# A change to a kernel

A Trainium2 kernel in Tile for eight cores. Each change is traced through the code before it is run; then its result is given, and at the end why.

## The inputs

From the reference program:

~~~python
D_MODEL = 2048
BATCH = 1
SEQ = 128
DEPTH = 1
DEC_BATCH = 1
DEC_SEQ = 512
PAST_LEN = 256
GRID_W = 64
N_HEADS_A = 8
HEAD_K = 128
HEAD_V = 128
WIDTH_A = N_HEADS_A * HEAD_V
N_GROUPS_B = 8
GROUP_C = 128
WIDTH_B = N_GROUPS_B * GROUP_C
MIX_WIDTH = WIDTH_A + WIDTH_B
SGU_CHUNK = 128
DELTA_CHUNK = 64
SHORT_CONV = 5
FFN_CONV = 3
D_FF = 5632
N_MOD = 6
EPS = 1e-6
QK_WIDTH = N_HEADS_A * HEAD_K
QKV_WIDTH = 2 * QK_WIDTH + WIDTH_A
IN_OFFSETS = (QKV_WIDTH, QKV_WIDTH + WIDTH_A, QKV_WIDTH + WIDTH_A + 2 * N_HEADS_A,
              QKV_WIDTH + WIDTH_A + 4 * N_HEADS_A, QKV_WIDTH + WIDTH_A + 4 * N_HEADS_A + WIDTH_B)
P_IN = QKV_WIDTH + WIDTH_A + 4 * N_HEADS_A + 2 * WIDTH_B
kernel_name = "hybrid_gdn_gmlp_flow_step"
_first_inputs = setup_float32
_narrow_inputs = setup_float32
~~~

The reference program's inputs, by name, type and shape, before any split over the cores:

~~~text
x_prompt: bfloat16 [1, 128, 2048]
x_sample: bfloat16 [1, 512, 2048]
state_fwd: bfloat16 [1, 1, 8, 128, 128]
state_bwd: bfloat16 [1, 1, 8, 128, 128]
c: bfloat16 [1, 2048]
c_ctx: bfloat16 [2048]
w_ada: bfloat16 [1, 2048, 12288]
b_ada: bfloat16 [1, 12288]
norm1_w: bfloat16 [1, 2048]
w_in: bfloat16 [1, 2048, 6176]
conv_a_w: bfloat16 [1, 1, 5, 3072]
a_log: bfloat16 [1, 2, 8]
dt_bias: bfloat16 [1, 2, 8]
gdn_norm_w: bfloat16 [1, 128]
sgu_norm_w: bfloat16 [1, 1024]
sgu_w: bfloat16 [1, 8, 128, 128]
sgu_b: bfloat16 [1, 8, 128]
w_out: bfloat16 [1, 2048, 2048]
norm2_w: bfloat16 [1, 2048]
w_up: bfloat16 [1, 2048, 11264]
ffn_conv_w: bfloat16 [1, 3, 3, 11264]
ffn_conv_b: bfloat16 [1, 11264]
w_down: bfloat16 [1, 5632, 2048]
final_norm_w: bfloat16 [2048]
~~~

## The kernel

This version passes the check below. Parts that the changes do not touch are left out, as marked.

~~~python
import ml_dtypes
import numpy as np
import concourse.bass as bass
from concourse import mybir
F32 = mybir.dt.float32
BF = mybir.dt.bfloat16
A = mybir.AluOpType
AF = mybir.ActivationFunctionType
AX = mybir.AxisListType.X
SP = {mybir.EngineType.SP}
ALLC = ("core_a", "core_b", "hbm")
GROUPS = [list(range(8))]
D = 2048
KT = 16
EPS = 1e-6
FF = 704
LEVELS = (1, 2, 4, 8, 16, 32, 64)
def input_shard_spec():
    return {
        "c": (None, ALLC),
        "c_ctx": (ALLC,),
        "w_ada": (None, ALLC, None),
# ... lines 23 to 36 left out
    ident = (p == f).astype(np.float32)
# ... lines 38 to 59 left out
def kernel(tc, ins, outs):
    nc = tc.nc
    te, ve, se, po, sy = nc.tensor, nc.vector, nc.scalar, nc.gpsimd, nc.sync
    def exchange(out, src, stream=None, **pat):
        with tc.collective(replica_groups=GROUPS, shared_outs=[out], sems=1, stream=stream) as cc:
            (recv,) = cc.sems
            inc = cc.remote_dma_broadcast_einops(out, src, remote_sem=recv, **pat)
            cc.wait_inc(recv, inc, acquire=[out])
    def gather(out, src, pattern="R p f -> S p R f", stream=None):
        exchange(out, src, stream, repeat=pattern)
    def alltoall(out, src, pattern="R p S f -> S p R f", stream=None):
        exchange(out, src, stream, rearrange=pattern)
    pid = nc.partition_id()
# ... lines 73 to 76 left out
    per = per_cm.__enter__()
# ... lines 78 to 81 left out
    def at(kb, shape, dt, name, bufs=1):
        return bg.tile(shape, dt, name=name, offset=int(kb * 1024), bufs=bufs)
    def bank(tag="f", dt=F32):
        return psp.tile([128, 512 if dt == F32 else 1024], dt, name="ps_" + tag, tag=tag)
    ca = per.tile([128, 256], BF, name="ca")
    sy.dma_start(out=ca[:], in_=ca_d[:, :])
    ident, ones = ca[:, 0:128], ca[:, 128:256]
    stA, stB, stC, stD = (per.tile([128, 128], BF, name="st" + n) for n in "ABCD")
    for st_ in (stB, stA, stD, stC):
        ve.memset(st_[:], 0.0)
    def rows(ap):
        return ap.rearrange("(a p) -> a p", p=128)
    se.dma_start(out=stB[0:2, :], in_=rows(ins["c_ctx"][:]))
    se.dma_start(out=stB[2:4, :], in_=rows(ins["c"][0, :]))
    se.dma_start(out=stA[0:96, :], in_=rows(ins["b_ada"][0, :]))
    se.dma_start(out=stA[96:112, :], in_=rows(ins["norm1_w"][0, :]))
    se.dma_start(out=stA[112:114, :], in_=rows(ins["norm2_w"][0, :]))
    se.dma_start(out=stA[114:116, :], in_=rows(ins["final_norm_w"][:]))
# ... lines 100 to 104 left out
    wab = per.tile([128, KT, 32], BF, name="wab")
    NCB = 256 + 512 + 7 * 128
    cb = per.tile([128, NCB], BF, name="cb")
# ... lines 108 to 110 left out
    adb = per.tile([128, 2, 2], BF, name="adb")
# ... lines 112 to 114 left out
    st0 = per.tile([128, 2, 128], BF, name="st0")
    sguw = per.tile([128, 128], BF, name="sguw")
    sgub = per.tile([1, 128], BF, name="sgub")
    snw = per.tile([128, 128], BF, name="snw")
    xo = per.tile([128, 5, 256], BF, name="xo")
    ada2 = [at(56 + 8 * q, [128, 2, 2048], BF, f"ada2_{q}") for q in range(4)]
    wo = at(100, [128, KT, 256], BF, "wo")
    def load_x(i):
        sy.dma_start(out=xt[i][:], in_=ins["x_prompt"][0] if i == 0 else ins["x_sample"][0, (i - 1) * 128 : i * 128, :])
    def load_w(dst, col):
        sy.dma_start(out=dst, in_=w_in[:, :, bass.ds(col + pid * 128, 128)])
    mhalf = per.tile([128, 1], F32, name="mhalf")
    po.memset(mhalf[:], -0.5)
    def rsqrt(out, src):
        po.tensor_tensor(out, src, mhalf[0 : out.shape[0], :].to_broadcast([out.shape[0], out.shape[-1]]), op=A.pow)
    with tc.manual_schedule(engines=SP):
# ... lines 131 to 137 left out
    csil = per.tile([128, 2, 2], BF, name="csil")
# ... lines 139 to 141 left out
    colA = per.tile([128, 128], F32, name="colA")
    mods = per.tile([128, 96, 2], F32, name="mods")
    def ada_mm(wtile, lo, n, pm):
        for t in range(n):
            for k in range(2):
                te.matmul(
                    pm[:, (lo + t) * 2 : (lo + t) * 2 + 2],
                    lhsT=wtile[:, k, t * 128 : (t + 1) * 128],
                    rhs=csil[:, k, :],
                    start=k == 0,
                    stop=k == 1,
                )
    def mod_sum(lo, n, rec):
        o = mods[:, lo : lo + n].rearrange("p t v -> p (t v)")
        ve.tensor_reduce(o, rec.rearrange("p r f -> p f r"), axis=AX, op=A.add)
        ve.tensor_tensor(
            mods[:, lo : lo + n],
            mods[:, lo : lo + n],
            colA[:, lo : lo + n].unsqueeze(2).to_broadcast([128, n, 2]),
            op=A.add,
        )
    ssx = per.tile([128, 6], F32, name="ssx")
    rsx = per.tile([128, 6], F32, name="rsx")
    hT = at(0, [128, KT, 640], BF, "hT")
    hflat = hT[:].rearrange("p k t -> p (k t)")
    def ss_act(i, a, b, c):
        se.activation(hflat[:, i * D + a : i * D + b], xt[i][:, a:b], AF.Square, accum_out=ssx[:, c : c + 1])
    def ss_dve(i, a, b, c):
        ve.scalar_tensor_tensor(
            hflat[:, i * D + a : i * D + b], xt[i][:, a:b], 1.0, xt[i][:, a:b], A.mult, A.mult, accum_out=ssx[:, c : c + 1]
        )
    def rstd_x(i):
        ve.tensor_scalar(rsx[:, i : i + 1], ssx[:, i : i + 1], 1.0 / D, EPS, A.mult, A.add)
        rsqrt(rsx[:, i : i + 1], rsx[:, i : i + 1])
    def scale_x(i):
        ve.tensor_scalar(xt[i][:], xt[i][:], rsx[:, i : i + 1], None, A.mult)
    first = per.tile([1, 1], BF, name="first")
    a1 = per.tile([128, 16, 2], F32, name="a1")
# ... lines 180 to 210 left out
        sy.dma_start(out=wab[:], in_=w_in[:, :, 4096:4128])
        sy.dma_start(out=cb[:], in_=cb_d[:, :])
        sy.dma_start(out=adb[:, 0, :], in_=ins["a_log"][0].rearrange("d h -> (d h)").partition_broadcast(128))
        sy.dma_start(out=adb[:, 1, :], in_=ins["dt_bias"][0].rearrange("d h -> (d h)").partition_broadcast(128))
# ... lines 215 to 218 left out
        sy.dma_start(out=stD[15:16, :], in_=ins["gdn_norm_w"][:, :])
# ... lines 220 to 223 left out
        sy.dma_start(out=snw[:], in_=ins["sgu_norm_w"][0].partition_broadcast(128))
        sy.dma_start(out=sguw[:], in_=ins["sgu_w"][0, 0])
        sy.dma_start(out=sgub[:], in_=ins["sgu_b"][0])
# ... lines 227 to 229 left out
        sy.dma_start(out=st0[:, 0, :], in_=ins["state_fwd"][0, 0, 0])
        sy.dma_start(out=st0[:, 1, :], in_=ins["state_bwd"][0, 0, 0])
# ... lines 232 to 234 left out
        sy.dma_start(out=xo[:, 0, :], in_=ins["x_prompt"][0, :, bass.ds(pid * 256, 256)])
# ... lines 236 to 246 left out
        sy.dma_start(out=stC[90:99, h * 64 : h * 64 + 64], in_=fcw[:, bass.ds(base + 640 + pid * FF, 64)])
# ... lines 248 to 266 left out
    CH = (1, 4, 2, 3, 0)
    GR = ((0, 2), (2, 4), (4, 5))
# ... lines 269 to 272 left out
    ZT = []
# ... lines 274 to 284 left out
    zm = per.tile([128, 7, 2, 128], BF, name="zm")
    wabs = per.tile([128, KT, 4], BF, name="wabs")
# ... lines 287 to 299 left out
    abt = per.tile([128, 5, 4], F32, name="abt")
    ve.tensor_copy(abt[:].rearrange("p c q -> p (c q)"), pab[:, 0:20])
    def small(name, dt=F32, shape=(128, 5, 2)):
        return per.tile(list(shape), dt, name=name)
# ... lines 304 to 335 left out
    E = per.tile([128, 5, 4, 128], BF, name="E")
# ... lines 337 to 359 left out
    colB = per.tile([128, 16], F32, name="colB")
# ... lines 361 to 369 left out
    def project(w, evac_s, evac_p):
        ps_, pp_ = bank("f"), bank("f")
        for k in range(KT):
            te.matmul(ps_[:], lhsT=w[:, k, :], rhs=hT[:, k, 128:640], start=k == 0, stop=k == KT - 1)
        for k in range(KT):
            te.matmul(pp_[:, 0:128], lhsT=w[:, k, :], rhs=hT[:, k, 0:128], start=k == 0, stop=k == KT - 1)
        evac_s(ps_[:])
        evac_p(pp_[:, 0:128])
    def conv_in(j):
        project(
            wq[:, j],
            lambda p: se.copy(xpad[:, j, 134:646], p),
            lambda p: ve.tensor_copy(xpad[:, j, 2:130], p),
        )
    def conv5(dst, i, j):
        off = 0 if i == 0 else 132 + (i - 1) * 128
        for s in range(5):
            te.matmul(
                dst, lhsT=xpad[:, j, off + s : off + s + 128], rhs=dconv[:, j * 5 + s, :], start=s == 0, stop=s == 4
            )
# ... lines 390 to 402 left out
    XX = at(47.5, [128, 5, 2, 256], BF, "XX")
    kqT = at(52.5, [128, 5, 256], BF, "kqT")
    ssq, rqk = small("ssq"), small("rqk")
    jk = per.tile([128, 128], BF, name="jk")
# ... lines 407 to 432 left out
    def ATt(i, d):
        return E[:, i, 2 * d, :]
# ... lines 435 to 441 left out
    conv5(pc[:, 0:128], 0, 2)
    se.activation(vv[:, 0], pc[:, 0:128], AF.Silu)
    pm2 = bank("f")
    for q in range(4):
        ada_mm(ada2[q], q * 16, 16, pm2)
    m2 = per.tile([128, 128], F32, name="m2")
    ve.tensor_copy(m2[:], pm2[:, 0:128])
    mr2 = at(90, [128, 8, 128], F32, "mr2")
    gather(mr2[:], m2[:])
    mod_sum(32, 64, mr2[:])
    mo = per.tile([128, 4, 2, 2], F32, name="mo")
    ve.tensor_copy(mo[:], mods[:, 32:96].rearrange("p (m t) v -> p m t v", m=4)[:, :, bass.ds(pid * 2, 2), :])
    a2 = per.tile([128, 2, 2], F32, name="a2")
    ve.scalar_tensor_tensor(
        a2[:], mo[:, 2], 1.0, colA[:, 112:114].unsqueeze(2).to_broadcast([128, 2, 2]), A.add, A.mult
    )
    wup = at(56, [128, KT, 1408], BF, "wup")
# ... lines 459 to 461 left out
        sy.dma_start(out=wup[:, :, h * 640 : h * 640 + 640], in_=wup_src[:, :, bass.ds(base + pid * FF, 640)])
# ... lines 463 to 465 left out
    def cols(ap, m, par):
        return ap.rearrange("p (b t m) -> p b t m", t=2, m=m)[:, :, par, :]
    def cols2(ap, m, par):
        return ap.rearrange("p d (b t m) -> p d b t m", t=2, m=m)[:, :, :, par, :]
    def compact(ap, m):
        return ap.rearrange("p d (b m) -> p d b m", m=m)
    for li, m in enumerate(LEVELS):
        last = m == 64
        for g, (lo, hi) in enumerate(GR):
# ... lines 475 to 477 left out
            for c in range(lo, hi):
                for d in range(2):
                    par = 1 - d
                    q = 2 * (c - lo) + d
                    te.matmul(
                        p1[:, q * 64 : q * 64 + 64],
                        lhsT=Lt[:, CH[c], d, :],
                        rhs=cols(XX[:, c, d, par * 128 : par * 128 + 128], m, par),
                        start=True,
                        stop=True,
                    )
            ve.tensor_tensor(
# ... lines 490 to 494 left out
            XS = XX[:, lo:hi].rearrange("p c d (s f) -> p (c d) s f", s=2)
            p2 = bank("g")
            if last:
                x0, x1_ = XX[:, lo:hi, 1, 0:64], XX[:, lo:hi, 0, 192:256]
                nn = (nq // 2) * 64
                te.matmul(p2[:, 0:nn], lhsT=ident, rhs=x0, start=True, stop=False)
                for c in range(lo, hi):
                    q = 2 * (c - lo)
                    o = (c - lo) * 64
                    te.matmul(
                        p1[:, 256 + o : 320 + o], lhsT=XX[:, c, 0, 0:128], rhs=z[:, q, 64:128], start=True, stop=True
                    )
                    te.matmul(
# ... lines 508 to 513 left out
                ve.tensor_tensor(x1_, x1_, p1[:, 256 : 256 + nn].rearrange("p (c m) -> p c m", m=64), op=A.add)
                se.copy(x0, p2[:, 0:nn].rearrange("p (c m) -> p c m", m=64))
                continue
            x0, x1_ = cols2(XS[:, :, 0, :], m, 0), cols2(XS[:, :, 1, :], m, 1)
            te.matmul(p2[:, 0 : nq * 64], lhsT=ident, rhs=x0, start=True, stop=False)
            for c in range(lo, hi):
                q = 2 * (c - lo)
                zf, zb = z[:, q, 0:128], z[:, q + 1, m : m + 128]
                Xf, Xb = XX[:, c, 0, 0:128], XX[:, c, 1, 128:256]
                o = q * 64
                te.matmul(p1[:, 256 + o : 320 + o], lhsT=Xf, rhs=cols(zf, m, 1), start=True, stop=True)
                te.matmul(p1[:, 320 + o : 384 + o], lhsT=zb, rhs=cols(Xb, m, 1), start=True, stop=True)
                te.matmul(p2[:, o : o + 64], lhsT=zf, rhs=cols(Xf, m, 0), start=False, stop=False)
                te.matmul(p2[:, o + 64 : o + 128], lhsT=Xb, rhs=cols(zb, m, 0), start=False, stop=c == hi - 1)
            ve.tensor_tensor(
                x1_, x1_, compact(p1[:, 256 : 256 + nq * 64].rearrange("p (q t) -> p q t", t=64), m), op=A.add
            )
            se.copy(x0, compact(p2[:, 0 : nq * 64].rearrange("p (q t) -> p q t", t=64), m))
        if li == 0:
            kdec = at(136, [128, 5, 2, 128], BF, "kdec")
# ... lines 534 to 536 left out
            for i in CH:
                for d in range(2):
                    if i > 0:
                        po.tensor_scalar(kbg[:, i, d, :], kn[:, i, :], beg[:, i, d : d + 1], 0.0, A.mult, A.add)
                        po.tensor_scalar(qdec[:, i, d, :], qn[:, i, :], egc[:, i, d : d + 1], 0.0, A.mult, A.add)
                    po.tensor_scalar(vb[:, i, d, :], vv[:, i, :], beta[:, i, d : d + 1], 0.0, A.mult, A.add)
                    po.tensor_scalar(kdec[:, i, d, :], kn[:, i, :], kdx[:, i, d : d + 1], 0.0, A.mult, A.add)
                if i > 0:
                    pQ = bank("g", BF)
                    for d in range(2):
                        te.transpose(pQ[:, d * 128 : d * 128 + 128], qdec[:, i, d, :], ident)
                    se.copy(qdT[:, i].rearrange("p d t -> p (d t)"), pQ[:, 0:256])
    def XT(i, d):
        return XX[:, CH.index(i), d, (1 - d) * 128 : (1 - d) * 128 + 128]
    for i in CH[:4]:
        pw = bank("g")
        for d in range(2):
            te.matmul(pw[:, d * 128 : d * 128 + 128], lhsT=kbg[:, i, d, :], rhs=XT(i, d), start=True, stop=True)
        se.mul(nwT[:, i].rearrange("p d t -> p (d t)"), pw[:, 0:256], -1.0)
    vn = at(52.5, [128, 5, 2, 128], BF, "vn")
    Sb = per.tile([128, 2, 4, 128], BF, name="Sb")
    Sf = at(55, [128, 2, 128], F32, "Sf")
    for s in range(4):
        for d in range(2):
            i = 1 + s if d == 0 else 4 - s
            sb = st0[:, d, :] if s == 0 else Sb[:, d, s, :]
            sf = st0[:, d, :] if s == 0 else Sf[:, d, :]
            pv = bank("g")
            te.matmul(pv[:, 0:128], lhsT=XT(i, d), rhs=vb[:, i, d, :], start=True, stop=False)
            te.matmul(pv[:, 0:128], lhsT=nwT[:, i, d, :], rhs=sb, start=False, stop=True)
            if d == 0:
                ve.tensor_copy(vn[:, i, d, :], pv[:, 0:128])
            else:
                se.copy(vn[:, i, d, :], pv[:, 0:128])
            if s < 3:
                te.matmul(pv[:, 128:256], lhsT=kdec[:, i, d, :], rhs=vn[:, i, d, :], start=True, stop=True)
                ve.scalar_tensor_tensor(
                    Sb[:, d, s + 1, :], sf, egl[:, i, d : d + 1], pv[:, 128:256], A.mult, A.add
                )
                ve.scalar_tensor_tensor(Sf[:, d, :], sf, egl[:, i, d : d + 1], pv[:, 128:256], A.mult, A.add)
    sto = per.tile([128, 2, 128], BF, name="sto")
    for d in range(2):
        pv = bank("g")
        te.matmul(pv[:, 0:128], lhsT=XT(0, d), rhs=vb[:, 0, d, :], start=True, stop=True)
        ve.tensor_copy(vn[:, 0, d, :], pv[:, 0:128])
        te.matmul(pv[:, 128:256], lhsT=kdec[:, 0, d, :], rhs=vn[:, 0, d, :], start=True, stop=True)
        se.copy(sto[:, d, :], pv[:, 128:256])
    def tokmajor(w, dst, func):
        ps_, pp_ = bank("f"), bank("f")
        for i in (1, 2, 3, 4, 0):
            o = pp_[:, 0:128] if i == 0 else ps_[:, (i - 1) * 128 : i * 128]
            for k in range(KT):
                te.matmul(
                    o, lhsT=hT[:, k, i * 128 : (i + 1) * 128], rhs=w[:, k, :], start=k == 0, stop=k == KT - 1
                )
        se.activation(dst[:, 1:5].rearrange("p c e -> p (c e)"), ps_[:], func)
        se.activation(dst[:, 0], pp_[:, 0:128], func)
    gsv = at(149, [128, 5, 128], BF, "gsv")
    uT = at(150.25, [128, 640], BF, "uT")
    sg = per.tile([128, 5, 128], BF, name="sg")
    tokmajor(wt[:, 0], gsv, AF.Gelu_apprx_tanh)
    sst = per.tile([128, 5], F32, name="sst")
    for i in range(5):
        ve.scalar_tensor_tensor(jk[:], gsv[:, i, :], 1.0, gsv[:, i, :], A.mult, A.mult, accum_out=sst[:, i : i + 1])
    ssr = per.tile([128, 8, 5], F32, name="ssr")
    gather(ssr[:], sst[:], stream="s")
    project(
        wu,
        lambda p: se.activation(uT[:, 128:640], p, AF.Gelu_apprx_tanh),
        lambda p: se.activation(uT[:, 0:128], p, AF.Gelu_apprx_tanh),
    )
    tokmajor(wt[:, 1], sg, AF.Silu)
    rsv = per.tile([128, 5], F32, name="rsv")
    ve.tensor_reduce(rsv[:], ssr[:].rearrange("p r f -> p f r"), axis=AX, op=A.add)
    ve.tensor_scalar(rsv[:], rsv[:], 1.0 / 1024, EPS, A.mult, A.add)
    rsqrt(rsv[:], rsv[:])
    pw_ = bank("f", BF)
    te.transpose(pw_[:, 0:128], sguw[:], ident)
    swT = per.tile([128, 128], BF, name="swT")
    ve.tensor_copy(swT[:], pw_[:, 0:128])
    obT = per.tile([128, 640], BF, name="obT")
    svn = at(152.75, [128, 5, 128], BF, "svn")
    pmx, pmp = bank("f"), bank("f")
    for i in range(5):
        ve.scalar_tensor_tensor(svn[:, i, :], gsv[:, i, :], rsv[:, i : i + 1], snw[:], A.mult, A.mult)
        o = pmp[:, 0:128] if i == 0 else pmx[:, (i - 1) * 128 : i * 128]
        te.matmul(o, lhsT=svn[:, i, :], rhs=swT[:], start=True, stop=False)
        te.matmul(o, lhsT=ones[0:1, :], rhs=sgub[:], start=False, stop=True)
    ve.tensor_tensor(obT[:, 128:640], pmx[:], uT[:, 128:640], op=A.mult)
    ve.tensor_tensor(obT[:, 0:128], pmp[:, 0:128], uT[:, 0:128], op=A.mult)
    obg = at(0, [128, 8, 640], BF, "obg")
    gather(obg[:], obT[:])
    pC_ = bank("f", BF)
    te.transpose(pC_[:, 0:128], stC[:], ident)
    colC = per.tile([128, 110], F32, name="colC")
    ve.tensor_copy(colC[:], pC_[:, 0:110])
    dgp = at(24, [128, 11, 9, 32], BF, "dgp")
    i32 = per.tile([128, 32], BF, name="i32")
    for q in range(4):
        ve.tensor_copy(i32[32 * q : 32 * q + 32, :], ident[32 * q : 32 * q + 32, 32 * q : 32 * q + 32])
    for ct in range(11):
        if ct < 10:
            w_ = colC[:, 0:90].rearrange("p (h t c) -> p h t c", h=2, c=5)[:, ct // 5, :, ct % 5]
        else:
            w_ = colC[:, 90:99]
        ve.tensor_tensor(
            dgp[:, ct],
            i32[:].unsqueeze(1).to_broadcast([128, 9, 32]),
            w_.unsqueeze(2).to_broadcast([128, 9, 32]),
# ... lines 646 to 648 left out
    for t in range(2):
        px = bank("f", BF)
        for i in range(5):
            te.transpose(px[:, i * 128 : (i + 1) * 128], xo[:, i, t * 128 : (t + 1) * 128], ident)
        ve.tensor_copy(xoT[:, t, :], px[:, 0:640])
    xres = at(32, [128, 2, 640], F32, "xres")
    SEG = ((0, 0, 128), (1, 128, 640))
    for t in range(2):
# ... lines 657 to 664 left out
        ve.scalar_tensor_tensor(
            xres[:, t, 128:640], ps_[:], mo[:, 0, t, 1:2], xoT[:, t, 128:640], A.mult, A.add
        )
        ve.scalar_tensor_tensor(
            xres[:, t, 0:128], pp_[:, 0:128], mo[:, 0, t, 0:1], xoT[:, t, 0:128], A.mult, A.add
        )
    sso = per.tile([128, 5], F32, name="sso")
    rso = per.tile([128, 5], F32, name="rso")
    oaS = [per.tile([128, n], BF, name=f"oaS{n}") for n in (384, 256)]
    oaG = [at(10, [128, 8, 384], BF, "oaG0"), at(16, [128, 8, 256], BF, "oaG1")]
    og = per.tile([128, 5, 128], BF, name="og")
    def out_set(chunks, lo, dst):
        po_, pto = bank("g"), bank("g", BF)
        hi = lo + len(chunks)
        for c, i in enumerate(chunks):
            o = po_[:, c * 128 : (c + 1) * 128]
            n = 0
            for d in range(2):
                s = i - 1 if d == 0 else 4 - i
                if i > 0:
                    sb = st0[:, d, :] if s == 0 else Sb[:, d, s, :]
                    te.matmul(o, lhsT=qdT[:, i, d, :], rhs=sb, start=n == 0, stop=False)
                    n += 1
                te.matmul(o, lhsT=ATt(i, d), rhs=vn[:, i, d, :], start=n == 0, stop=d == 1)
                n += 1
            se.activation(jk[:], o, AF.Square, accum_out=sso[:, lo + c : lo + c + 1])
        ve.tensor_scalar(rso[:, lo:hi], sso[:, lo:hi], 1.0 / 128, EPS, A.mult, A.add)
        rsqrt(rso[:, lo:hi], rso[:, lo:hi])
        for c, i in enumerate(chunks):
            ve.scalar_tensor_tensor(
                og[:, lo + c, :], po_[:, c * 128 : (c + 1) * 128], rso[:, lo + c : lo + c + 1], sg[:, i, :], A.mult, A.mult
            )
            te.transpose(pto[:, c * 128 : (c + 1) * 128], og[:, lo + c, :], ident)
        ve.tensor_scalar(dst, pto[:, 0 : len(chunks) * 128], colB[:, 15:16], None, A.mult)
    idf = per.tile([128, 128], F32, name="idf")
    ve.tensor_copy(idf[:], ident)
    out_set((0, 2, 3), 0, oaS[0][:])
    gather(oaG[0][:], oaS[0][:])
    out_set((1, 4), 3, oaS[1][:])
    gather(oaG[1][:], oaS[1][:], stream="b")
    x1 = at(37, [128, 2, 640], F32, "x1")
    SETS = (
        (384, ((0, 128, 0, 0), (256, 256, 128, 1))),
        (256, ((128, 128, 0, 1), (512, 128, 128, 1))),
    )
    xm = [per.tile([128, 2, 386], BF, name="xmA"), per.tile([128, 2, 256], BF, name="xmB")]
    ve.tensor_copy(xm[0][:, :, 384:386], mo[:, 1])
    h2 = [at(108, [128, 8, 2, 386], BF, "h2A"), at(120.5, [128, 8, 2, 256], BF, "h2B")]
    rsB = [at(52.5, [128, 384], F32, "rsA"), at(54, [128, 256], F32, "rsBB")]
    for si in range(2):
        N, segs = SETS[si]
        sq = at((146.5, 148)[si], [128, 2, N], BF, f"sq{si}")
        for t in range(2):
            pb = bank("f")
            for r in range(8):
                te.matmul(
                    pb[:, 0:N], lhsT=wo[:, r, t * 128 : (t + 1) * 128], rhs=oaG[si][:, r, :], start=r == 0, stop=r == 7
                )
            for c0, n, o, v in segs:
                ve.scalar_tensor_tensor(
                    x1[:, t, c0 : c0 + n],
                    pb[:, o : o + n],
                    mo[:, 0, t, v : v + 1],
                    xres[:, t, c0 : c0 + n],
                    A.mult,
                    A.add,
                )
                ve.tensor_scalar(xm[si][:, t, o : o + n], x1[:, t, c0 : c0 + n], a2[:, t, v : v + 1], None, A.mult)
                se.activation(sq[:, t, o : o + n], x1[:, t, c0 : c0 + n], AF.Square)
        gather(h2[si][:].rearrange("p r t f -> p r (t f)"), xm[si][:].rearrange("p t f -> p (t f)"), stream=(None, "b")[si])
        nt = N // 128
        pss = bank("g")
        for c in range(nt):
            for t in range(2):
                te.matmul(
                    pss[:, c : c + 1],
                    lhsT=sq[:, t, c * 128 : (c + 1) * 128],
                    rhs=ones[:, 0:1],
                    start=t == 0,
                    stop=t == 1,
                )
        ssl = per.tile([128, nt], F32, name=f"ssl{si}")
        se.copy(ssl[:], pss[:, 0:nt])
        ssg = per.tile([128, 8, nt], F32, name=f"ssg{si}")
        gather(ssg[:], ssl[:], stream="s")
        rsl = per.tile([128, nt], F32, name=f"rsl{si}")
        ve.tensor_reduce(rsl[:], ssg[:].rearrange("p r f -> p f r"), axis=AX, op=A.add)
        ve.tensor_scalar(rsl[:], rsl[:], 1.0 / D, EPS, A.mult, A.add)
        rsqrt(rsl[:], rsl[:])
        pbc = bank("g")
        for c in range(nt):
            te.matmul(
                pbc[:, c * 128 : (c + 1) * 128],
                lhsT=rsl[:, c : c + 1].to_broadcast([128, 128]),
                rhs=idf[:],
                start=True,
                stop=True,
            )
        ve.tensor_copy(rsB[si][:], pbc[:, 0:N])
    str_ = at(149, [128, 8, 256], BF, "str")
    gather(str_[:], sto[:].rearrange("p d e -> p (d e)"), stream="s")
    for d in range(2):
        sy.dma_start(out=outs[2 + d][0, 0].rearrange("h k e -> k h e"), in_=str_[:, :, d * 128 : d * 128 + 128])
    wdn = at(0, [128, 6, D], BF, "wdn")
    wd = ins["w_down"][0]
    for i in range(4):
        for j in range(4):
            sy.dma_start(
                out=wdn[32 * j : 32 * j + 32, i, :], in_=wd[128 * j + 32 * i : 128 * j + 32 * i + 32, :]
            )
    for n, b in enumerate((0, 1, 2, 4)):
        sy.dma_start(out=wdn[32 * n : 32 * n + 32, 4, :], in_=wd[512 + 32 * b : 544 + 32 * b, :])
    for n, b in enumerate((3, 5)):
        sy.dma_start(out=wdn[32 * n : 32 * n + 32, 5, :], in_=wd[512 + 32 * b : 544 + 32 * b, :])
    PADW = 660 + 130
    pads = at(129, [128, 11, PADW], BF, "pads")
    ve.memset(pads[:, :, 0:66], 0.0)
    ve.memset(pads[:, :, 594:661], 0.0)
    ve.memset(pads[:, :, 789:790], 0.0)
    ve.memset(pads[:, :, 65:659].rearrange("p c (r f) -> p c r f", f=66)[:, :, :, 0:2], 0.0)
    biasC = per.tile([128, 11, 2], F32, name="biasC")
    def pgrid(ct):
        return pads[:, ct, 0:660].rearrange("p (r f) -> p r f", r=10)
    ORDER = (4, 9, 10, 0, 1, 2, 3, 5, 6, 7, 8)
    def up(si, ct):
        N = SETS[si][0]
        M = 386 if si == 0 else 256
        ps_ = bank("f" if ct % 2 else "g")
        for k in range(KT):
            te.matmul(
                ps_[:, 0:M],
                lhsT=wup[:, k, ct * 128 : (ct + 1) * 128],
                rhs=h2[si][:, k // 2, k % 2, :],
                start=k == 0,
                stop=k == KT - 1,
            )
        if si == 0:
            ve.tensor_copy(biasC[:, ct, :], ps_[:, 384:386])
        ts = bg_ts(si)
        ve.tensor_tensor(ts[:, 0:N], ps_[:, 0:N], rsB[si][:], op=A.mult)
        g = pgrid(ct)
        if si == 0:
            se.activation(pads[:, ct, 661:789], ts[:, 0:128], AF.Identity, bias=biasC[:, ct, 0:1])
            se.activation(
                g[:, 3:7, 1:65],
                ts[:, 128:384].rearrange("p (r f) -> p r f", r=4),
                AF.Identity,
                bias=biasC[:, ct, 1:2],
            )
        else:
            for h in range(2):
                se.activation(
                    g[:, 1 + 6 * h : 3 + 6 * h, 1:65],
                    ts[:, h * 128 : h * 128 + 128].rearrange("p (r f) -> p r f", r=2),
                    AF.Identity,
                    bias=biasC[:, ct, 1:2],
                )
    cnt = [0, 0]
    def bg_ts(si):
        cnt[0] += 1
        return at(100 + 1.5 * (cnt[0] % 4), [128, 384], F32, f"ts{cnt[0]}")
    for ct in ORDER:
        up(0, ct)
    actT = at(45, [128, 6, 640], BF, "actT")
    def conv(blocks):
        pcs = [bank("f") for _ in range(4)]
        order = [(i, cg, ct) for i in range(4) for cg, ct in blocks[i]]
        for tap in range(9):
            dy, dx = tap // 3, tap % 3
            for i, cg, ct in order:
                r = slice(32 * i, 32 * i + 32)
                te.matmul(
                    pcs[i][32 * cg : 32 * cg + 32, :],
                    lhsT=dgp[r, ct, tap, :],
                    rhs=pgrid(ct)[r, dy : dy + 8, dx : dx + 64],
                    start=tap == 0,
                    stop=tap == 8,
                    tile_position=(32 * i, 32 * cg),
                    skip_group_check=True,
                )
        pcp = [bank("g") for _ in range(4)]
        for tap in range(3):
            for i, cg, ct in order:
                r = slice(32 * i, 32 * i + 32)
                te.matmul(
                    pcp[i][32 * cg : 32 * cg + 32, 0:128],
                    lhsT=dgp[r, ct, 3 + tap, :],
                    rhs=pads[r, ct, 660 + tap : 788 + tap],
                    start=tap == 0,
                    stop=tap == 2,
                    tile_position=(32 * i, 32 * cg),
                    skip_group_check=True,
                )
        return pcs, pcp
    def bcol(blocks, name):
        b = per.tile([128, 4], F32, name=name)
        for i in range(4):
            for cg, ct in blocks[i]:
                ve.tensor_copy(
                    b[32 * cg : 32 * cg + 32, i : i + 1], colC[32 * i : 32 * i + 32, 99 + ct : 100 + ct]
                )
        return b
    TAIL = (
        ((0, 4), (1, 10), (2, 9)),
        ((0, 4), (1, 10), (2, 9)),
        ((0, 4), (2, 9), (3, 10)),
        ((0, 4), (2, 9), (3, 10)),
    )
    GATE = tuple(tuple((j, j) for j in range(4)) for _ in range(4))
    VAL = tuple(tuple((j, 5 + j) for j in range(4)) for _ in range(4))
    bT, bG, bV = bcol(TAIL, "bT"), bcol(GATE, "bG"), bcol(VAL, "bV")
    def segs(pcs, pcp, i):
        return ((pcs[i][:, 0:512], 128, 640), (pcp[i][:, 0:128], 0, 128))
    def tail():
        pcs, pcp = conv(TAIL)
        gtl = at(115.5, [128, 2, 640], BF, "gtl")
        for i in range(4):
            for src, a, b in segs(pcs, pcp, i):
                if i < 2:
                    se.activation(gtl[64:96, i, a:b], src[0:32], AF.Silu, bias=bT[0:32, i : i + 1])
                    gx = gt5[i]
                    se.activation(gx[96:128, a:b], src[32:64], AF.Silu, bias=bT[32:64, i : i + 1])
                else:
                    se.activation(gt5[i - 2][64:96, a:b], src[0:32], AF.Silu, bias=bT[0:32, i : i + 1])
        for i in range(4):
            for src, a, b in segs(pcs, pcp, i):
                if i < 2:
                    ve.scalar_tensor_tensor(
                        actT[32 * i : 32 * i + 32, 4, a:b],
                        src[64:96],
                        bT[64:96, i : i + 1],
                        gtl[64:96, i, a:b],
                        A.add,
                        A.mult,
                    )
                else:
                    o = actT[64:128, 4, a:b] if i == 2 else actT[0:64, 5, a:b]
                    ve.scalar_tensor_tensor(
                        o, src[64:128], bT[64:128, i : i + 1], gt5[i - 2][64:128, a:b], A.add, A.mult
                    )
    gt5 = [at(113 + 1.25 * q, [128, 640], BF, f"gt5_{q}") for q in range(2)]
    gts = at(108, [128, 4, 640], BF, "gts")
    for n, ct in enumerate(ORDER):
        up(1, ct)
        if n == 2:
            tail()
        if n == 6:
            pcs, pcp = conv(GATE)
            for i in range(4):
                for src, a, b in segs(pcs, pcp, i):
                    se.activation(gts[:, i, a:b], src, AF.Silu, bias=bG[:, i : i + 1])
    pcs, pcp = conv(VAL)
    for i in range(4):
        for src, a, b in segs(pcs, pcp, i):
            ve.scalar_tensor_tensor(actT[:, i, a:b], src, bV[:, i : i + 1], gts[:, i, a:b], A.add, A.mult)
    KORD = (4, 5, 0, 1, 2, 3)
    yall = []
    for g, (c0, N) in enumerate(((0, 256), (256, 256), (512, 128))):
        part = at(56 + 8 * (g % 2), [128, 16, N], BF, f"part{g}")
        for t in range(16):
            ps_ = bank("fg"[t % 2])
            for n, k in enumerate(KORD):
                kk = 64 if k == 5 else 128
                te.matmul(
                    ps_[:, 0:N],
                    lhsT=wdn[0:kk, k, t * 128 : (t + 1) * 128],
                    rhs=actT[0:kk, k, c0 : c0 + N],
                    start=n == 0,
                    stop=n == 5,
                )
            if t % 2:
                se.copy(part[:, t, :], ps_[:, 0:N])
            else:
                ve.tensor_copy(part[:, t, :], ps_[:, 0:N])
        rec = at(72 + 8 * (g % 2), [128, 8, 2 * N], BF, f"rec{g}")
        alltoall(rec[:], part[:].rearrange("p (s t) f -> p s (t f)", s=8))
        pr = bank("f")
        for r in range(8):
            te.matmul(pr[:, 0 : 2 * N], lhsT=ident, rhs=rec[:, r, :], start=r == 0, stop=r == 7)
        x2 = at(129 + 2 * (g % 2), [128, 2, N], F32, f"x2_{g}")
        sq2 = at(133 + g % 2, [128, 2, N], BF, f"sq2_{g}")
        xf = at(135 + g % 2, [128, 2, N], BF, f"xf_{g}")
        for t in range(2):
            for a in range(0, N, 128):
                v = 0 if c0 + a == 0 else 1
                ve.scalar_tensor_tensor(
                    x2[:, t, a : a + 128],
                    pr[:, t * N + a : t * N + a + 128],
                    mo[:, 3, t, v : v + 1],
                    x1[:, t, c0 + a : c0 + a + 128],
                    A.mult,
                    A.add,
                )
            ve.tensor_scalar(xf[:, t, :], x2[:, t, :], colA[:, 114 + t : 115 + t], None, A.mult)
            se.activation(sq2[:, t, :], x2[:, t, :], AF.Square)
        for a in range(0, N, 128):
            ysd = per.tile([128, 258], BF, name="ysd", tag="ysd", bufs=2)
            py = bank("g", BF)
            for t in range(2):
                te.transpose(py[:, t * 128 : t * 128 + 128], xf[:, t, a : a + 128], ident)
            pz = bank("g")
            for t in range(2):
                te.matmul(pz[:, 0:1], lhsT=sq2[:, t, a : a + 128], rhs=ones[:, 0:1], start=t == 0, stop=t == 1)
            se.copy(ysd[:, 0:256], py[:, 0:256])
            ve.tensor_copy(ysd[:, 256:257], pz[:, 0:1])
            ve.tensor_tensor(ysd[:, 257:258], pz[:, 0:1], ysd[:, 256:257], op=A.subtract)
            n = (c0 + a) // 128
            yr = at(108 + 4.1875 * n, [128, 8, 258], BF, f"yr{n}")
            gather(yr[:], ysd[:])
            rsy = per.tile([128, 1], F32, name="rsy", tag="rsy", bufs=2)
            ve.tensor_reduce(rsy[:], yr[:, :, 256:258], axis=mybir.AxisListType.XY, op=A.add)
            po.tensor_scalar(rsy[:], rsy[:], 1.0 / D, EPS, A.mult, A.add)
            rsqrt(rsy[:], rsy[:])
            yo = at(88 + 4 * (n % 2), [128, 8, 256], BF, f"yo{n}")
            ve.tensor_scalar(yo[:, 0:4], yr[:, 0:4, 0:256], rsy[:], None, A.mult)
            se.mul(yo[:, 4:8], yr[:, 4:8, 0:256], rsy[:])
            dst = outs[0][0] if n == 0 else outs[1][0, (n - 1) * 128 : n * 128, :]
            sy.dma_start(out=dst, in_=yo[:].rearrange("p r f -> p (r f)"))
    ps_cm.__exit__(None, None, None)
    bg_cm.__exit__(None, None, None)
    per_cm.__exit__(None, None, None)
~~~

## The check

Each version is built for the chip and then run in the instruction-level simulator with its race detector on. The run must end, and the outputs must be finite and agree with the reference within bounds. A version can fail by a data race, a semaphore race, a deadlock, NaN or inf, wrong values, a read of memory that it has not written, or a refusal by the build. The simulator fills memory that was never written with NaN and refuses most reads of bytes that still belong to an earlier tile. Tile gives a tile its slot at its first write; tiles of one tag take their slots in the order in which the code first writes them, while other ready work may be reordered; a deadlock over slots is found when the kernel is built.

## Change 1, to the kernel above

~~~diff
--- before.py
+++ after.py
@@ -698,14 +698,14 @@
         ve.tensor_scalar(dst, pto[:, 0 : len(chunks) * 128], colB[:, 15:16], None, A.mult)
     idf = per.tile([128, 128], F32, name="idf")
     ve.tensor_copy(idf[:], ident)
-    out_set((0, 2, 3), 0, oaS[0][:])
+    out_set((0, 1, 2), 0, oaS[0][:])
     gather(oaG[0][:], oaS[0][:])
-    out_set((1, 4), 3, oaS[1][:])
+    out_set((3, 4), 3, oaS[1][:])
     gather(oaG[1][:], oaS[1][:], stream="b")
     x1 = at(37, [128, 2, 640], F32, "x1")
     SETS = (
-        (384, ((0, 128, 0, 0), (256, 256, 128, 1))),
-        (256, ((128, 128, 0, 1), (512, 128, 128, 1))),
+        (384, ((0, 128, 0, 0), (128, 256, 128, 1))),
+        (256, ((384, 256, 0, 1),)),
     )
     xm = [per.tile([128, 2, 386], BF, name="xmA"), per.tile([128, 2, 256], BF, name="xmB")]
     ve.tensor_copy(xm[0][:, :, 384:386], mo[:, 1])
@@ -805,57 +805,48 @@
         g = pgrid(ct)
         if si == 0:
             se.activation(pads[:, ct, 661:789], ts[:, 0:128], AF.Identity, bias=biasC[:, ct, 0:1])
-            se.activation(
-                g[:, 3:7, 1:65],
-                ts[:, 128:384].rearrange("p (r f) -> p r f", r=4),
-                AF.Identity,
-                bias=biasC[:, ct, 1:2],
-            )
-        else:
-            for h in range(2):
-                se.activation(
-                    g[:, 1 + 6 * h : 3 + 6 * h, 1:65],
-                    ts[:, h * 128 : h * 128 + 128].rearrange("p (r f) -> p r f", r=2),
-                    AF.Identity,
-                    bias=biasC[:, ct, 1:2],
-                )
+        se.activation(
+            g[:, 1 + 4 * si : 5 + 4 * si, 1:65],
+            ts[:, N - 256 : N].rearrange("p (r f) -> p r f", r=4),
+            AF.Identity,
+            bias=biasC[:, ct, 1:2],
+        )
     cnt = [0, 0]
     def bg_ts(si):
         cnt[0] += 1
         return at(100 + 1.5 * (cnt[0] % 4), [128, 384], F32, f"ts{cnt[0]}")
-    for ct in ORDER:
-        up(0, ct)
     actT = at(45, [128, 6, 640], BF, "actT")
-    def conv(blocks):
+    def conv(blocks, si):
         pcs = [bank("f") for _ in range(4)]
         order = [(i, cg, ct) for i in range(4) for cg, ct in blocks[i]]
+        r0, nr = ((0, 3), (3, 5))[si]
         for tap in range(9):
             dy, dx = tap // 3, tap % 3
             for i, cg, ct in order:
                 r = slice(32 * i, 32 * i + 32)
                 te.matmul(
-                    pcs[i][32 * cg : 32 * cg + 32, :],
+                    pcs[i][32 * cg : 32 * cg + 32, 0 : nr * 64],
                     lhsT=dgp[r, ct, tap, :],
-                    rhs=pgrid(ct)[r, dy : dy + 8, dx : dx + 64],
+                    rhs=pgrid(ct)[r, r0 + dy : r0 + dy + nr, dx : dx + 64],
                     start=tap == 0,
                     stop=tap == 8,
                     tile_position=(32 * i, 32 * cg),
                     skip_group_check=True,
                 )
-        pcp = [bank("g") for _ in range(4)]
-        for tap in range(3):
-            for i, cg, ct in order:
-                r = slice(32 * i, 32 * i + 32)
-                te.matmul(
-                    pcp[i][32 * cg : 32 * cg + 32, 0:128],
-                    lhsT=dgp[r, ct, 3 + tap, :],
-                    rhs=pads[r, ct, 660 + tap : 788 + tap],
-                    start=tap == 0,
-                    stop=tap == 2,
-                    tile_position=(32 * i, 32 * cg),
-                    skip_group_check=True,
-                )
-        return pcs, pcp
+        if si == 0:
+            for tap in range(3):
+                for i, cg, ct in order:
+                    r = slice(32 * i, 32 * i + 32)
+                    te.matmul(
+                        pcs[i][32 * cg : 32 * cg + 32, 192:320],
+                        lhsT=dgp[r, ct, 3 + tap, :],
+                        rhs=pads[r, ct, 660 + tap : 788 + tap],
+                        start=tap == 0,
+                        stop=tap == 2,
+                        tile_position=(32 * i, 32 * cg),
+                        skip_group_check=True,
+                    )
+        return pcs
     def bcol(blocks, name):
         b = per.tile([128, 4], F32, name=name)
         for i in range(4):
@@ -873,54 +864,50 @@
     GATE = tuple(tuple((j, j) for j in range(4)) for _ in range(4))
     VAL = tuple(tuple((j, 5 + j) for j in range(4)) for _ in range(4))
     bT, bG, bV = bcol(TAIL, "bT"), bcol(GATE, "bG"), bcol(VAL, "bV")
-    def segs(pcs, pcp, i):
-        return ((pcs[i][:, 0:512], 128, 640), (pcp[i][:, 0:128], 0, 128))
-    def tail():
-        pcs, pcp = conv(TAIL)
-        gtl = at(115.5, [128, 2, 640], BF, "gtl")
+    NA = 320
+    def conv_tail(si):
+        pcs = conv(TAIL, si)
+        gtl = at(115.5 + 1.25 * si, [128, 2, NA], BF, f"gtl{si}")
+        gt5 = [at(113 + 1.25 * si + 0.625 * q, [128, NA], BF, f"gt5{si}_{q}") for q in range(2)]
+        c = slice(si * NA, si * NA + NA)
         for i in range(4):
-            for src, a, b in segs(pcs, pcp, i):
-                if i < 2:
-                    se.activation(gtl[64:96, i, a:b], src[0:32], AF.Silu, bias=bT[0:32, i : i + 1])
-                    gx = gt5[i]
-                    se.activation(gx[96:128, a:b], src[32:64], AF.Silu, bias=bT[32:64, i : i + 1])
-                else:
-                    se.activation(gt5[i - 2][64:96, a:b], src[0:32], AF.Silu, bias=bT[0:32, i : i + 1])
+            src = pcs[i][:, 0:NA]
+            if i < 2:
+                se.activation(gtl[64:96, i, :], src[0:32], AF.Silu, bias=bT[0:32, i : i + 1])
+                se.activation(gt5[i][96:128, :], src[32:64], AF.Silu, bias=bT[32:64, i : i + 1])
+            else:
+                se.activation(gt5[i - 2][64:96, :], src[0:32], AF.Silu, bias=bT[0:32, i : i + 1])
         for i in range(4):
-            for src, a, b in segs(pcs, pcp, i):
-                if i < 2:
-                    ve.scalar_tensor_tensor(
-                        actT[32 * i : 32 * i + 32, 4, a:b],
-                        src[64:96],
-                        bT[64:96, i : i + 1],
-                        gtl[64:96, i, a:b],
-                        A.add,
-                        A.mult,
-                    )
-                else:
-                    o = actT[64:128, 4, a:b] if i == 2 else actT[0:64, 5, a:b]
-                    ve.scalar_tensor_tensor(
-                        o, src[64:128], bT[64:128, i : i + 1], gt5[i - 2][64:128, a:b], A.add, A.mult
-                    )
-    gt5 = [at(113 + 1.25 * q, [128, 640], BF, f"gt5_{q}") for q in range(2)]
-    gts = at(108, [128, 4, 640], BF, "gts")
-    for n, ct in enumerate(ORDER):
-        up(1, ct)
-        if n == 2:
-            tail()
-        if n == 6:
-            pcs, pcp = conv(GATE)
-            for i in range(4):
-                for src, a, b in segs(pcs, pcp, i):
-                    se.activation(gts[:, i, a:b], src, AF.Silu, bias=bG[:, i : i + 1])
-    pcs, pcp = conv(VAL)
-    for i in range(4):
-        for src, a, b in segs(pcs, pcp, i):
-            ve.scalar_tensor_tensor(actT[:, i, a:b], src, bV[:, i : i + 1], gts[:, i, a:b], A.add, A.mult)
+            src = pcs[i][:, 0:NA]
+            if i < 2:
+                ve.scalar_tensor_tensor(
+                    actT[32 * i : 32 * i + 32, 4, c], src[64:96], bT[64:96, i : i + 1], gtl[64:96, i, :], A.add, A.mult
+                )
+            else:
+                o = actT[64:128, 4, c] if i == 2 else actT[0:64, 5, c]
+                ve.scalar_tensor_tensor(
+                    o, src[64:128], bT[64:128, i : i + 1], gt5[i - 2][64:128, :], A.add, A.mult
+                )
+    gts = [at(108 + 2.5 * si, [128, 4, NA], BF, f"gts{si}") for si in range(2)]
+    def conv_gate(si):
+        pcs = conv(GATE, si)
+        for i in range(4):
+            se.activation(gts[si][:, i, :], pcs[i][:, 0:NA], AF.Silu, bias=bG[:, i : i + 1])
+    def conv_val(si):
+        pcs = conv(VAL, si)
+        for i in range(4):
+            ve.scalar_tensor_tensor(
+                actT[:, i, si * NA : si * NA + NA], pcs[i][:, 0:NA], bV[:, i : i + 1], gts[si][:, i, :], A.add, A.mult
+            )
     KORD = (4, 5, 0, 1, 2, 3)
-    yall = []
-    for g, (c0, N) in enumerate(((0, 256), (256, 256), (512, 128))):
-        part = at(56 + 8 * (g % 2), [128, 16, N], BF, f"part{g}")
+    DOWN = (
+        (0, 320, ((0, 96, 128), (96, 96, 224), (192, 128, 0))),
+        (320, 192, ((0, 96, 320), (96, 96, 416))),
+        (512, 128, ((0, 128, 512),)),
+    )
+    def down(g):
+        c0, N, _ = DOWN[g]
+        part = at((56, 66, 72)[g], [128, 16, N], BF, f"part{g}")
         for t in range(16):
             ps_ = bank("fg"[t % 2])
             for n, k in enumerate(KORD):
@@ -936,50 +923,77 @@
                 se.copy(part[:, t, :], ps_[:, 0:N])
             else:
                 ve.tensor_copy(part[:, t, :], ps_[:, 0:N])
-        rec = at(72 + 8 * (g % 2), [128, 8, 2 * N], BF, f"rec{g}")
+        rec = at((76, 86, 92)[g], [128, 8, 2 * N], BF, f"rec{g}")
         alltoall(rec[:], part[:].rearrange("p (s t) f -> p s (t f)", s=8))
-        pr = bank("f")
-        for r in range(8):
-            te.matmul(pr[:, 0 : 2 * N], lhsT=ident, rhs=rec[:, r, :], start=r == 0, stop=r == 7)
-        x2 = at(129 + 2 * (g % 2), [128, 2, N], F32, f"x2_{g}")
-        sq2 = at(133 + g % 2, [128, 2, N], BF, f"sq2_{g}")
-        xf = at(135 + g % 2, [128, 2, N], BF, f"xf_{g}")
+        return rec
+    def finish_tokens(g, rec):
+        c0, N, tiles = DOWN[g]
+        x2 = at((129, 131.5, 133)[g], [128, 2, N], F32, f"x2_{g}")
+        sq2 = at((134, 135.25, 136)[g], [128, 2, N], BF, f"sq2_{g}")
+        xf = at((136.5, 137.75, 138.5)[g], [128, 2, N], BF, f"xf_{g}")
         for t in range(2):
-            for a in range(0, N, 128):
-                v = 0 if c0 + a == 0 else 1
+            pr = bank("fg"[t])
+            for r in range(8):
+                te.matmul(
+                    pr[:, 0:N], lhsT=ident, rhs=rec[:, r, t * N : t * N + N], start=r == 0, stop=r == 7
+                )
+            for o, n, c in ((0, 192, 128), (192, 128, 0)) if g == 0 else ((0, N, c0),):
+                v = 1 if c else 0
                 ve.scalar_tensor_tensor(
-                    x2[:, t, a : a + 128],
-                    pr[:, t * N + a : t * N + a + 128],
-                    mo[:, 3, t, v : v + 1],
-                    x1[:, t, c0 + a : c0 + a + 128],
-                    A.mult,
-                    A.add,
-                )
-            ve.tensor_scalar(xf[:, t, :], x2[:, t, :], colA[:, 114 + t : 115 + t], None, A.mult)
+                    x2[:, t, o : o + n], pr[:, o : o + n], mo[:, 3, t, v : v + 1], x1[:, t, c : c + n], A.mult, A.add
+                )
+            se.mul(xf[:, t, :], x2[:, t, :], colA[:, 114 + t : 115 + t])
             se.activation(sq2[:, t, :], x2[:, t, :], AF.Square)
-        for a in range(0, N, 128):
-            ysd = per.tile([128, 258], BF, name="ysd", tag="ysd", bufs=2)
-            py = bank("g", BF)
+        nt = len(tiles)
+        ysd = at((139, 140.75, 142)[g], [128, nt, 258], BF, f"ysd{g}")
+        if nt > 1:
+            ve.memset(ysd[96:128], 0.0)
+        pz = bank("g")
+        for q, (o, n, _) in enumerate(tiles):
+            py = bank("f", BF)
             for t in range(2):
-                te.transpose(py[:, t * 128 : t * 128 + 128], xf[:, t, a : a + 128], ident)
-            pz = bank("g")
+                te.transpose(py[0:n, t * 128 : t * 128 + 128], xf[:, t, o : o + n], ident)
             for t in range(2):
-                te.matmul(pz[:, 0:1], lhsT=sq2[:, t, a : a + 128], rhs=ones[:, 0:1], start=t == 0, stop=t == 1)
-            se.copy(ysd[:, 0:256], py[:, 0:256])
-            ve.tensor_copy(ysd[:, 256:257], pz[:, 0:1])
-            ve.tensor_tensor(ysd[:, 257:258], pz[:, 0:1], ysd[:, 256:257], op=A.subtract)
-            n = (c0 + a) // 128
-            yr = at(108 + 4.1875 * n, [128, 8, 258], BF, f"yr{n}")
-            gather(yr[:], ysd[:])
-            rsy = per.tile([128, 1], F32, name="rsy", tag="rsy", bufs=2)
-            ve.tensor_reduce(rsy[:], yr[:, :, 256:258], axis=mybir.AxisListType.XY, op=A.add)
-            po.tensor_scalar(rsy[:], rsy[:], 1.0 / D, EPS, A.mult, A.add)
-            rsqrt(rsy[:], rsy[:])
-            yo = at(88 + 4 * (n % 2), [128, 8, 256], BF, f"yo{n}")
-            ve.tensor_scalar(yo[:, 0:4], yr[:, 0:4, 0:256], rsy[:], None, A.mult)
-            se.mul(yo[:, 4:8], yr[:, 4:8, 0:256], rsy[:])
-            dst = outs[0][0] if n == 0 else outs[1][0, (n - 1) * 128 : n * 128, :]
-            sy.dma_start(out=dst, in_=yo[:].rearrange("p r f -> p (r f)"))
+                te.matmul(
+                    pz[0:n, q : q + 1], lhsT=sq2[:, t, o : o + n], rhs=ones[:, 0:1], start=t == 0, stop=t == 1
+                )
+            se.copy(ysd[0:n, q, 0:256], py[0:n, 0:256])
+            ve.tensor_copy(ysd[0:n, q, 256:257], pz[0:n, q : q + 1])
+            ve.tensor_tensor(ysd[0:n, q, 257:258], pz[0:n, q : q + 1], ysd[0:n, q, 256:257], op=A.subtract)
+        yr = at((108, 120.25, 108)[g], [128, 8, nt * 258], BF, f"yr{g}")
+        gather(yr[:], ysd[:].rearrange("p q f -> p (q f)"))
+        yv = yr[:].rearrange("p r (q f) -> p r q f", q=nt)
+        rsy = per.tile([128, nt], F32, name=f"rsy{g}")
+        for q, (o, n, c) in enumerate(tiles):
+            ve.tensor_reduce(rsy[:, q : q + 1], yv[:, :, q, 256:258], axis=mybir.AxisListType.XY, op=A.add)
+        ve.tensor_scalar(rsy[:], rsy[:], 1.0 / D, EPS, A.mult, A.add)
+        rsqrt(rsy[:], rsy[:])
+        for q, (o, n, c) in enumerate(tiles):
+            yo = at(24 + 4 * ((g * 3 + q) % 3), [128, 8, 256], BF, f"yo{g}_{q}")
+            ve.tensor_scalar(yo[0:n, 0:5], yv[0:n, 0:5, q, 0:256], rsy[0:n, q : q + 1], None, A.mult)
+            se.mul(yo[0:n, 5:8], yv[0:n, 5:8, q, 0:256], rsy[0:n, q : q + 1])
+            dst = outs[0][0] if c == 0 else outs[1][0, c - 128 : c - 128 + n, :]
+            sy.dma_start(out=dst, in_=yo[0:n].rearrange("p r f -> p (r f)"))
+    for ct in ORDER:
+        up(0, ct)
+    for n, ct in enumerate(ORDER):
+        up(1, ct)
+        if n == 1:
+            conv_tail(0)
+        if n == 3:
+            conv_gate(0)
+        if n == 5:
+            conv_val(0)
+        if n == 8:
+            conv_tail(1)
+            conv_gate(1)
+    conv_val(1)
+    recs = [down(0)]
+    recs.append(down(1))
+    finish_tokens(0, recs[0])
+    recs.append(down(2))
+    finish_tokens(1, recs[1])
+    finish_tokens(2, recs[2])
     ps_cm.__exit__(None, None, None)
     bg_cm.__exit__(None, None, None)
     per_cm.__exit__(None, None, None)
~~~

### Trace

1. Hunks in diff order.
 - `out_set` chunks become (0,1,2) and (3,4); `SETS` segments become x1 columns 0:128 and 128:384, then 384:640.
 - `up` has one grid activation for both sets, at rows `1 + 4*si : 5 + 4*si`.
 - `conv` takes `si`, writes 3 or 5 grid rows, and puts the prompt in columns 192:320 of the same `f` banks. `pcp` in `g` banks is gone.
 - Tail, gate and val become per-`si` functions with `gtl`, `gt5` and `gts` split in halves. `gts` and `actT` are named before the `up(0, ct)` loop.
 - `DOWN` has groups of 320, 192 and 128 columns. `part`, `rec`, `x2`, `sq2`, `xf`, `ysd`, `yr` and `yo` have new offsets.
 - There is one `yr` gather per group, with 96-row tiles and a memset of `ysd[96:128]`.
 - The driver order is new.

2. Do chunks and columns agree? Set 0 holds chunks 0,1,2 in `oaS[0]` columns 0:384. Segment (0,128,0,0) is the prompt; (128,256,128,1) puts o=128:384 into x1 128:384, chunks 1 and 2. Set 1 puts o=0:256 into 384:640, chunks 3 and 4. In `out_set`, i=1, d=1 gives s=3 and reads `Sb[:, 1, 3]`, written at s=2; i=4, d=1 gives s=0 and reads `st0`. The last `og` index is 3+1=4 of 5. These agree.

3. `up`: at si=0, N=384, so `ts[:, 128:384]` fills rows 1:5, which are tokens 0..255 at width 64. At si=1, `ts[:, 0:256]` fills rows 5:9. Rows 0 and 9 and the side columns come from the unchanged memsets. All ten rows are covered.

4. Does the early conv read rows not yet written? For si=0, r0=0 and nr=3, so dy=2 reads rows 2:5; the highest is 4, from `up(0, ct)`, and every `up(0)` precedes the first conv. For si=1, r0=3 and nr=5, so dy=0 reads 3:8 and dy=2 reads 5:10. `conv_tail(1)` and `conv_gate(1)` come after n=8, when ORDER has done 4,9,10,0,1,2,3,5,6. Tail needs 4,9,10 and gate 0..3. `conv_val(1)` follows all eleven. The prompt reads 660..789, written by `pads[:, ct, 661:789]` and the memsets of 660 and 789. No unwritten byte is read.

5. Does the prompt's `start=tap == 0` harm the grid sums in the same bank? The Trainium skill's PSUM page says a first matmul clears written bits, not data, over the bank in the quadrants written. The nine grid taps end (`stop=tap == 8`) before the three prompt taps begin, so no open group loses its bits, and columns 0:192 and 192:320 are disjoint. Could row tiles collide? Row tile i writes only `pcs[i]`, and four live tiles have four banks; within one, the `cg` blocks are separate quadrants. The next conv reaches those banks only after their evacuations. Closed.

6. Unwritten quadrants: TAIL with i<2 writes cg 0,1,2, and 0:32, 32:64, 64:96 are read. With i≥2 it writes 0,2,3, and 0:32 and 64:128 are read. `gt5[0][96:128]` comes from i=0 and `gt5[0][64:96]` from i=2, both before the vector read of 64:128. Gate and val write all four quadrants. Complete.

7. Slots of tag `f`: a conv holds four, and all are evacuated before another `f` tile is first written. `finish_tokens` uses one `f` and one `g` for `pr`, then `pz` in `g` and `py` in `f`, each freed by reads that need nothing later. The pool lines are left out, but the old code held four of each tag. No cycle appears.

8. SBUF spans in KiB.
 - `gts` 108–110.5–113, `gt5` 113–115.5, `gtl` 115.5–118, all inside `h2A` (108–120.06). `gts` is named before `up(0)` reads `h2A`: does it steal the bytes? A slot is taken at first write, in `conv_gate(0)`, after all of `up(0)`. It does not.
 - `part` 56–66, 66–72, 72–76 and `rec` 76–86, 86–92, 92–96 lie over `wup` (56–100), last read by `up(1)`.
 - `x2` 129–131.5–133–134, `sq2` 134–135.25–136–136.5, `xf` 136.5–137.75–138.5–139, `ysd` 139–140.51, 140.75–141.76, 142–142.5. All lie over `pads`, last read by `conv_val(1)`.
 - `yr0` 12384 bytes, 108–120.09; `yr1` 120.25–128.31; `yr2` 108–112.03.
 - `yo` at 24, 28, 32, ending at 36: above `wdn` (24), below `x1` (37), over `dgp` and `xres`, both dead.

9. `yr2` reuses bytes of `yr0`, and peers write it remotely. Can a fast core overwrite a slow core's `yr0`? `exchange` declares `shared_outs=[out]`, and a collective has ready signals its peers wait for; the old `rec` already alternated two offsets under that interface. Locally, `yr0`'s last readers are in `finish_tokens(0)`, ahead of `yr2` in code and depending on nothing later. No race or cycle results.

10. Token order into the output. `actT` columns 0:192 are sample 0..191, 192:320 the prompt, 320:640 sample 192..511. Group 0 uses x1 128:320 with v=1, then 0:128 with v=0. Group 1 at c0=320 is sample 192..383, x1 320:512. Group 2 at 512 is sample 384..511, x1 512:640. Destinations c-128 are 0, 96, 192, 288, 384, with lengths 96,96,96,96,128, totalling 512. `rec[:, r, t*N : t*N+N]` matches the `(t f)` packing. Exact cover.

11. The 96-row tiles: `te.transpose(py[0:n], xf[:, t, o:o+n], ident)` takes [128,96] and gives [96,128], in BF on both sides. `pz[0:n, q]` has a 96-column stationary operand. Are `ysd` rows 96:128 defined for the gather? The memset covers them for groups 0 and 1; the q=2 tile of group 0 overwrites its part later, in tracked order. For group 2, n=128. `rsy` on padded rows is 0/D+EPS, finite. In `pz`, each q's start follows the finished group before it, and data stay. `pr[:, 0:N]` and `ps_[:, 0:320]` fit 512 columns.

12. Operands: `se.mul` with a [128,1] F32 column has the form of the old `yo` scaling. `scalar_tensor_tensor` has one PSUM tensor. `rsqrt` on GpSimd sees only SBUF.

13. Weighing: no fault was found. The riskiest access is the remote write of `yr2` over `yr0`, closed by `shared_outs=[out]`; next is the early naming of `gts`, closed by the slot being given at first write. The forecast is that the version passes.

Verdict before the run: it passes the check (chance of passing: 85 in 100).

### Result

The version passed the check.

## Why change 1 passed

A near version read memory that it had not written, or went out of bounds:

~~~text
concourse.bass_interp.WorkerFailure: Worker process crashed during simulation: 2 (exit code 1), 3 (exit code 1), 4 (exit code 1), 5 (exit code 1), 6 (exit code 1), 8 (exit code 1)
Worker 2 raised RuntimeError: Attempt to read data for sbuf tensor rsy0_3919 (id: 178) accessed memory that's partially uninitialized
(The other workers' errors are in this exception's `raised`, and on stderr.)
~~~

From that version to this one:

~~~diff
--- before.py
+++ after.py
@@ -966,5 +966,5 @@
         rsy = per.tile([128, nt], F32, name=f"rsy{g}")
         for q, (o, n, c) in enumerate(tiles):
-            ve.tensor_reduce(rsy[0:n, q : q + 1], yv[0:n, :, q, 256:258], axis=mybir.AxisListType.XY, op=A.add)
+            ve.tensor_reduce(rsy[:, q : q + 1], yv[:, :, q, 256:258], axis=mybir.AxisListType.XY, op=A.add)
         ve.tensor_scalar(rsy[:], rsy[:], 1.0 / D, EPS, A.mult, A.add)
         rsqrt(rsy[:], rsy[:])
~~~

The place where the near version broke is the two-step use of `rsy` on 96-row tiles. Group 0's tiles have n = 96, 96, 128, yet `ve.tensor_scalar(rsy[:], rsy[:], 1.0 / D, EPS, A.mult, A.add)` reads all 128 partitions of all three columns. The rule, from the check and the message: every byte that a `tensor_scalar` reads must have been written.

Here `ve.tensor_reduce(rsy[:, q : q + 1], yv[:, :, q, 256:258], ...)` writes all 128 rows. Its own input is defined because `ve.memset(ysd[96:128], 0.0)` fills the rows that the 96-row copies skip, and `gather(yr[:], ...)` carries them to every `yr`. The padded rows give 0/D + EPS, which is finite and never stored, since `yo[0:n]` is sent out.

The near version reduced only `rsy[0:n, ...]`, leaving rows 96:128 of columns 0 and 1 unwritten, with column 2 full. The message names the tensor and not the instruction, but the whole-tile `tensor_scalar` is the reader behind "rsy0_3919 ... partially uninitialized": it is the first read of `rsy` in the code, and the later reads depend on what it writes. The memset stood in that version too, so it alone did not suffice. The kernel before the change used 128-row tiles with `yr[:, :, 256:258]`, so its `rsy` was always full.

On a chip. No chip run of this version is shown, and a pass in the simulator leaves that open.

The trace in hindsight. The forecast was right. Step 11 decided it: the memset defines `ysd[96:128]`, and padded `rsy` rows become "0/D+EPS, finite". It did not quote the full-partition reduce, which is what the near version lacked, and step 13 ranked `yr2` over `yr0` as riskiest instead. Step 7 rested on left-out pool lines and on the old bank count; step 9 leaned partly on the old `rec` reuse and on `shared_outs`. The pass settles step 9's doubt for the simulator only; a deadlock over slots, step 7's doubt, would have been found when the kernel was built.

To carry over. When tiles shrink below 128 rows, check that every whole-tile read, including a scalar step after a reduce, finds all its rows written: for example by a full-partition write whose input padding is itself defined, as for `rsy` here, or by a memset of the rows that the shorter writes skip, as for `ysd`.
